# A change to a kernel

A Trainium2 kernel in Tile for eight cores. Each change is traced through the code before it is run; then its result is given, and at the end why.

## The inputs

From the reference program:

~~~python
D_MODEL = 2048
BATCH = 1
SEQ = 256
DEPTH = 1
MIX_WIDTH = D_MODEL
DA_WIDTH = MIX_WIDTH // 2
RW_WIDTH = MIX_WIDTH - DA_WIDTH
DA_HEADS = 8
DA_V_DIM = DA_WIDTH // DA_HEADS
DA_QK_DIM = DA_V_DIM // 2
RW_HEAD_SIZE = 64
RW_HEADS = RW_WIDTH // RW_HEAD_SIZE
RW_DECAY_LORA = 64
RW_A_LORA = 64
RW_GATE_LORA = 160
IN_COLS = 3 * DA_WIDTH + 3 * RW_WIDTH
Q_BLOCK = 128
N_GROUPS = 4
EXPERTS_PER_GROUP = 8
N_EXPERTS = N_GROUPS * EXPERTS_PER_GROUP
TOP_K_IN_GROUP = 2
D_EXPERT = 512
MOE_BLOCK = 128
NORM_EPS = 1e-6
LN_X_EPS = 64e-5
kernel_name = 'hybrid_diffattn_rwkv7_hmoe'
~~~

The reference program's inputs, by name, type and shape, before any split over the cores:

~~~text
x: bfloat16 [1, 256, 2048]
g_mix: bfloat16 [1, 2048]
w_in: bfloat16 [1, 2048, 6144]
w_out: bfloat16 [1, 2048, 2048]
da_lambda_q1: bfloat16 [1, 64]
da_lambda_k1: bfloat16 [1, 64]
da_lambda_q2: bfloat16 [1, 64]
da_lambda_k2: bfloat16 [1, 64]
da_subln_g: bfloat16 [1, 128]
rw_mu_x: bfloat16 [1, 3, 2048]
rw_mu_rkv: bfloat16 [1, 3, 1024]
rw_w0: bfloat16 [1, 1024]
rw_w1: bfloat16 [1, 2048, 64]
rw_w2: bfloat16 [1, 64, 1024]
rw_a0: bfloat16 [1, 1024]
rw_a1: bfloat16 [1, 2048, 64]
rw_a2: bfloat16 [1, 64, 1024]
rw_g1: bfloat16 [1, 2048, 160]
rw_g2: bfloat16 [1, 160, 1024]
rw_k_k: bfloat16 [1, 1024]
rw_k_a: bfloat16 [1, 1024]
rw_r_k: bfloat16 [1, 16, 64]
rw_ln_w: bfloat16 [1, 1024]
rw_ln_b: bfloat16 [1, 1024]
g_ffn: bfloat16 [1, 2048]
moe_w_group: bfloat16 [1, 2048, 4]
moe_b_group: bfloat16 [1, 4]
moe_w_expert: bfloat16 [1, 2048, 32]
moe_b_expert: bfloat16 [1, 4, 8]
moe_w_gate: bfloat16 [1, 32, 2048, 512]
moe_w_up: bfloat16 [1, 32, 2048, 512]
moe_w_down: bfloat16 [1, 32, 512, 2048]
g_final: bfloat16 [2048]
~~~

## The kernel

This version passes the check below. Parts that the changes do not touch are left out, as marked.

~~~python
import math
import numpy as np
import ml_dtypes
from concourse import mybir
import concourse.bass as bass
from concourse.masks import make_identity
BF = mybir.dt.bfloat16
F32 = mybir.dt.float32
F32R = mybir.dt.float32r
ALU = mybir.AluOpType
ACT = mybir.ActivationFunctionType
AX = mybir.AxisListType
GROUP = [list(range(8))]
DEPSYNC = mybir.DependencyInfo(mybir.DependencyClass.Sync, mybir.DependencyReason.DATA)
LAM_INIT = 0.8 - 0.6 * math.exp(0.0)
CH = 64
def input_shard_spec():
    E = ("core_a", "core_b", "hbm")
    return {
        "w_out": (None, None, E),
        "rw_w1": (None, None, E), "rw_a1": (None, None, E), "rw_g1": (None, None, E),
        "rw_w2": (None, None, E), "rw_a2": (None, None, E), "rw_g2": (None, None, E),
        "rw_mu_rkv": (None, None, E),
        "rw_w0": (None, E), "rw_a0": (None, E), "rw_k_k": (None, E), "rw_k_a": (None, E),
        "rw_ln_w": (None, E), "rw_ln_b": (None, E), "rw_r_k": (None, E, None),
        "g_ffn": (None, E), "g_final": (E,),
        "moe_w_group": (None, E, None), "moe_w_expert": (None, E, None),
# ... lines 28 to 30 left out
def _consts():
    p = np.arange(128)[:, None]
    f = np.arange(128)[None, :]
    same = (p // 64) == (f // 64)
# ... lines 35 to 45 left out
    cols += [c1, c2]
    cb = np.concatenate([c.astype(np.float32) for c in cols], axis=1).astype(ml_dtypes.bfloat16)
    al = np.zeros((8, 128, 256), np.float32)
    j = np.arange(256)[None, :]
    for c in range(8):
        d = (128 + np.arange(128)[:, None]) - j
        al[c] = np.where(d >= 0, -(2.0 ** -(c + 1)) * d, -1e30)
    return cb, al
def kernel(tc, ins, outs):
    nc = tc.nc
    V, S, P, T, D = nc.vector, nc.scalar, nc.gpsimd, nc.tensor, nc.sync
# ... lines 57 to 60 left out
    K = 1024
    Q, R1, RING, WK = 0, 32 * K, 84 * K, 148 * K
    class Place:
        def __init__(self, pool, segs):
            self.pool, self.segs, self.named = pool, [list(x) for x in segs], {}
        def tile(self, shape, dt, name, offset=None):
            nb = (int(np.prod(shape[1:])) * (2 if dt == BF else 4) + 31) // 32 * 32
            if offset is None and name in self.named:
                offset = self.named[name]
            if offset is None:
                seg = next(x for x in self.segs if x[0] + nb <= x[1])
                offset = seg[0]
                seg[0] += nb
                self.named[name] = offset
            return self.pool.tile(list(shape), dt, name=name, offset=offset)
    with tc.sbuf_pool(name="keep", bufs=1) as kp, tc.sbuf_pool(name="arena", bufs=1) as ar:
        pA_cm, pD_cm = tc.psum_pool(name="psA", bufs=6), tc.psum_pool(name="psD", bufs=2)
        pools = {"A": pA_cm.__enter__(), "D": pD_cm.__enter__()}
        ep = Place(ar, [])
        wk = Place(ar, [(WK, WK + 38 * K)])
        def ps(shape=(128, 512), dt=F32, w="A"):
            n = int(np.prod(shape[1:]))
            full = pools[w].tile([128, 512 if dt == F32 else 1024], dt, tag="bank", name="bank")
            ap = full[0:shape[0], 0:n]
            if len(shape) == 3:
                ap = ap.rearrange("p (a b) -> p a b", a=shape[1])
            elif len(shape) == 4:
                ap = ap.rearrange("p (a b c) -> p a b c", a=shape[1], b=shape[2])
            return ap
        idb_t = kp.tile([128, 128], BF, name="idb_t")
        idf_t = kp.tile([128, 128], F32, name="idf_t")
        idb, idf = idb_t[:], idf_t[:]
        for t_ in (idb, idf):
            P.memset(t_, 0.0)
            make_identity(nc, t_, nomemset=True)
        xt = ep.tile([128, 2, 2048], BF, name="xt", offset=RING + 32 * K)
        for b in range(2):
            D.dma_start(out=xt[:, b], in_=ins["x"][0, b * 128:(b + 1) * 128, :])
        gm = wk.tile([128, 16], BF, name="gm")
        S.dma_start(out=gm[:], in_=ins["g_mix"][0].rearrange("(p k) -> p k", p=128))
        mux = wk.tile([128, 3, 16], BF, name="mux")
        S.dma_start(out=mux[:], in_=ins["rw_mu_x"][0].rearrange("m (p k) -> p m k", p=128))
        lr = ep.tile([128, 16 * 36], BF, name="lr", offset=RING + 40 * K)
        l_w = lr[:, 0:128].rearrange("p (k c) -> p k c", k=16)
        l_a = lr[:, 128:256].rearrange("p (k c) -> p k c", k=16)
        l_g = lr[:, 256:576].rearrange("p (k c) -> p k c", k=16)
        S.dma_start(out=l_w, in_=ins["rw_w1"][0].rearrange("(p k) c -> p k c", p=128))
        S.dma_start(out=l_a, in_=ins["rw_a1"][0].rearrange("(p k) c -> p k c", p=128))
        S.dma_start(out=l_g, in_=ins["rw_g1"][0].rearrange("(p k) c -> p k c", p=128))
        S.preload_act_table_set("natural_log_exp_and_others")
        WB = RING + 48 * K
        wb = {q: ep.tile([128, 16, 128], BF, name=f"wb{q}", offset={3: R1, 4: R1 + 4 * K, 5: R1 + 8 * K, 0: WB, 1: WB + 4 * K, 2: WB + 8 * K}[q]) for q in (3, 4, 5, 0, 1, 2)}
        win = {q: ep.tile([128, 16, 128], F32R, name=f"win{q}", offset=o) for q, o in ((3, R1 + 28 * K), (4, R1 + 36 * K), (5, R1 + 44 * K), (0, Q + 16 * K), (1, Q + 24 * K))}
        win2_off = R1 + 36 * K
        def load_win(q):
            return D.dma_start(out=wb[q][:], in_=ins["w_in"][0].rearrange("(p k) c -> p k c", p=128)[:, :, bass.ds(pid * 128 + 1024 * q, 128)])
        load_win(3)
        cb = kp.tile([128, cb_np.shape[1]], BF, name="cb")
        D.dma_start(out=cb[:], in_=cb_d[:, :])
        load_win(4)
        load_win(5)
        pr = wk.tile([16, 128], BF, name="pr")
        P.memset(pr[:], 0.0)
        def load_pr():
            P.dma_start(out=pr[0:3, :], in_=ins["rw_mu_rkv"][0])
            for i, n in enumerate(("rw_w0", "rw_a0", "rw_k_k", "rw_k_a", "rw_ln_w", "rw_ln_b")):
                P.dma_start(out=pr[3 + i:4 + i, :], in_=ins[n][0:1, :])
            P.dma_start(out=pr[9:10, :], in_=ins["rw_r_k"][0].rearrange("h n -> (h n)").rearrange("(o n) -> o n", o=1))
        w2w = kp.tile([128, 128], BF, name="w2w")
        w2a = kp.tile([128, 128], BF, name="w2a")
        g2 = kp.tile([128, 2, 128], BF, name="g2")
        V.memset(w2w[:], 0.0)
        V.memset(w2a[:], 0.0)
        V.memset(g2[:], 0.0)
        D.dma_start(out=w2w[0:64, :], in_=ins["rw_w2"][0])
        D.dma_start(out=w2a[64:128, :], in_=ins["rw_a2"][0])
        D.dma_start(out=g2[0:80], in_=ins["rw_g2"][0].rearrange("(p two) c -> p two c", two=2))
        load_win(0)
        m_su = cb[:, 0:128]
        m_si = cb[:, 128:256]
        m_lev = [cb[:, 384 + 128 * i:512 + 128 * i] for i in range(6)]
        m_rank = cb[:, 1152:1280]
        eps_t = kp.tile([128, 6], F32, name="eps_t")
        for i, v in enumerate((1e-6, 64e-5, 0.0, 1.0, -0.5)):
            V.memset(eps_t[:, i:i + 1], v)
        eps6, eps_ln, one_b, mhalf = eps_t[:, 0:1], eps_t[:, 1:2], eps_t[:, 3:4], eps_t[:, 4:5]
        ones_t = kp.tile([128, 128], F32, name="ones_t")
        V.memset(ones_t[:], 1.0)
        ones = ones_t[:]
        onesb_t = kp.tile([128, 128], BF, name="onesb_t")
        V.memset(onesb_t[:], 1.0)
        onesb = onesb_t[:]
        iot_t = kp.tile([128, 64], F32, name="iot_t")
        P.iota(iot_t[:], pattern=[[1, 64]], base=0, channel_multiplier=0, allow_small_or_imprecise_dtypes=True)
        iot = iot_t[:]
        rev_t = kp.tile([128, 8], F32, name="rev_t")
        V.tensor_scalar(rev_t[:], iot[:, 0:8], -1.0, 8.0, op0=ALU.mult, op1=ALU.add)
        rev8 = rev_t[:]
        estk_t = wk.tile([128, 64], F32, name="estk_t")
        rst_t = wk.tile([128, 4, 64], F32, name="rst_t")
# ... lines 161 to 163 left out
        sc = wk.tile([128, 257], F32, name="sc")
        V.memset(sc[:, 0:1], 0.0)
        raws = [wk.tile([128, 257], F32, name=f"raw{i}") for i in range(3)]
        for t_ in raws:
            V.memset(t_[:, 0:1], 0.0)
        zwa = wk.tile([128, 256], F32, name="zwa")
        zg = wk.tile([128, 2, 256], F32, name="zg")
        V.memset(zg[:], 0.0)
        LW = ep.tile([128, 16, 128], F32R, name="LW", offset=R1 + 12 * K)
        zsrc = ep.tile([128, 16, 56], F32, name="zsrc", offset=R1 + 20 * K)
        P.memset(zsrc[:], 0.0)
        P.tensor_copy(LW[:, :, 72:128], zsrc[:])
        for j, (l, o, n) in enumerate(((l_w, 0, 8), (l_a, 8, 8), (l_g, 16, 20))):
            P.tensor_copy(LW[:, :, o:o + n], l)
            P.tensor_tensor(LW[:, :, 36 + o:36 + o + n], l, mux[:, j, :].unsqueeze(2).to_broadcast([128, 16, n]), op=ALU.mult)
        load_pr()
        AZ, RZ, BZ, KZ, VZ, YZ = (wk.tile([128, 4, 2, CH], F32, name=n) for n in ("AZ", "RZ", "BZ", "KZ", "VZ", "YZ"))
        qz = wk.tile([128, 2, 256], F32, name="qz")
        kd = wk.tile([128, 256], F32, name="kd")
        vd = ep.tile([128, 256], F32, name="vd", offset=R1 + 50 * K)
        vt = wk.tile([128, 2, 128], F32, name="vt")
        cfx = wk.tile([128, 3, 128], F32, name="cfx")
        P.tensor_copy(cfx[:, 1:3].rearrange("p a f -> p (a f)"), cb[:, 1280:1536])
        P.tensor_copy(cfx[:, 0], cb[:, 256:384])
        blk1, c1, c2 = cfx[:, 0], cfx[:, 1], cfx[:, 2]
        w2wf, w2af, g2f = (wk.tile(sh, F32, name=n) for n, sh in (("w2wf", [128, 128]), ("w2af", [128, 128]), ("g2f", [128, 2, 128])))
        P.tensor_copy(w2wf[:], w2w[:])
        P.tensor_copy(w2af[:], w2a[:])
        P.tensor_copy(g2f[:], g2[:])
        ENG = mybir.EngineType
        ms = tc.manual_schedule(engines={ENG.PE, ENG.Activation, ENG.DVE, ENG.Pool})
        ms.__enter__()
        gmf = wk.tile([128, 16], F32, name="gmf")
        V.tensor_copy(gmf[:], gm[:])
        XT = ep.tile([128, 16, 256], F32R, name="XT", offset=Q)
        ssx = wk.tile([128, 2], F32, name="ssx")
        junk = ep.tile([128, 2048], BF, name="junk", offset=RING + 44 * K)
        def evac(k, k4):
            kt = k4 * 4 + k
            if k4 % 2:
                S.activation(XT[:, kt, :], pts[k4][:, k, :], ACT.Copy, scale=gmf[:, kt:kt + 1])
            else:
                V.tensor_scalar(XT[:, kt, :], pts[k4][:, k, :], gmf[:, kt:kt + 1], None, op0=ALU.mult)
        ko = [4 * k4 + k for k in range(4) for k4 in range(4)]
        def mm(pp, w, i0, i1):
            for i in range(i0, i1):
                T.matmul(pp, lhsT=w[:, ko[i], :], rhs=XT[:, ko[i], :], start=(i == 0), stop=(i == 15))
        V.tensor_copy(win[3][:, 0:8], wb[3][:, 0:8])
        P.tensor_copy(win[3][:, 8:16], wb[3][:, 8:16])
        S.activation(junk[:], xt[:, 0, :], ACT.Square, accum_out=ssx[:, 0:1])
        pts = [ps((128, 4, 256), BF) for _ in range(4)]
        for b in range(2):
            for k4 in range(4):
                for k in range(4):
                    T.transpose(pts[k4][:, k, b * 128:(b + 1) * 128], xt[:, b, k4 * 4 + k::16], idb)
        for k in range(4):
            for k4 in range(4):
                evac(k, k4)
        S.activation(junk[:], xt[:, 1, :], ACT.Square, accum_out=ssx[:, 1:2])
        S.copy(win[4][:], wb[4][:])
        V.tensor_copy(win[5][:], wb[5][:])
        pr0 = ps((128, 256))
        pl = ps((128, 256))
        mm(pr0, win[3], 0, 16)
        mm(pl, LW, 0, 16)
        lnx = wk.tile([128, 2], F32, name="lnx")
        rsx = wk.tile([128, 2], F32, name="rsx")
        S.activation(lnx[:], ssx[:], ACT.Ln, bias=eps6, scale=1.0 / 2048)
        S.activation(rsx[:], lnx[:], ACT.Exp, scale=-0.5)
        dg = ep.tile([128, 2, 128], F32, name="dg", offset=RING + 60 * K)
        for b in range(2):
            V.tensor_scalar(dg[:, b, :], idf, rsx[:, b:b + 1], None, op0=ALU.mult)
        V.tensor_tensor(estk_t[:], idf[:, 0:64], idf[:, 64:128], op=ALU.add)
        estk = estk_t[:]
        prb = ps((128, 256))
        T.matmul(prb, lhsT=ones, rhs=dg[:].rearrange("p b c -> p (b c)"), start=True, stop=True)
        rbc = kp.tile([128, 256], F32, name="rbc")
        S.copy(rbc[:], prb)
        ppt = ps((128, 16), BF)
        T.transpose(ppt, pr[:], idb[0:16, 0:16])
        prm = kp.tile([128, 16], F32, name="prm")
        V.tensor_copy(prm[:], ppt)
        c_mu = [prm[:, i:i + 1] for i in range(3)]
        c_w0, c_a0 = prm[:, 3:4], prm[:, 4:5]
        c_kk, c_ka, c_lnw, c_lnb, c_rk = (prm[:, i:i + 1] for i in (5, 6, 7, 8, 9))
        omka = kp.tile([128, 1], F32, name="omka")
        V.tensor_scalar(omka[:], c_ka, -1.0, 1.0, op0=ALU.mult, op1=ALU.add)
        pp1 = ps((128, 256))
        V.tensor_tensor(sc[:, 1:257], pl, rbc[:], op=ALU.mult)
        pz = ps((128, 256))
        T.matmul(pz, lhsT=c1, rhs=sc[:, 1:257], start=True, stop=False)
        T.matmul(pz, lhsT=c2, rhs=sc[:, 0:256], start=False, stop=True)
        mm(pp1, win[4], 0, 16)
        zl = wk.tile([128, 256], F32, name="zl")
        ze = ep.tile([128, 256], F32, name="ze", offset=RING + 61 * K)
        V.tensor_scalar(ze[:], pz, -40.0, None, op0=ALU.max)
        V.tensor_scalar(ze[0:32, :], ze[0:32, :], 2.0, None, op0=ALU.mult)
        S.activation(ze[:], ze[:], ACT.Exp, scale=-1.0)
        S.copy(zl[32:64, :], pz[32:64, :])
        S.activation(ze[:], ze[:], ACT.Ln, bias=one_b)
        S.activation(zl[0:32, :], ze[0:32, :], ACT.Exp, scale=-1.0)
        S.activation(zl[64:96, :], ze[64:96, :], ACT.Exp, scale=-1.0)
        zl_done = V.tensor_scalar(zl[0:32, :], zl[0:32, :], 2.0, -1.0, op0=ALU.mult, op1=ALU.add)
        with tc.collective(replica_groups=GROUP, shared_outs=[zwa[:], zg[:]], sems=1) as cc:
            (recv,) = cc.sems
            inc = 0
            for dst, src in ((zwa[0:64, :], zl[0:8, :]), (zwa[64:128, :], zl[32:40, :]),
                             (zg[0:80, 0, :], zl[64:74, :]), (zg[0:80, 1, :], zl[74:84, :])):
                inc += cc.remote_dma_broadcast_einops(dst, src, remote_sem=recv, repeat="R p f -> S (R p) f")
            cc.wait_inc(recv, inc, acquire=[zwa[:], zg[:]])
        for t_ in (BZ, KZ, VZ, AZ, RZ):
            P.memset(t_[:], 0.0)
        P.memset(qz[:], 0.0)
        P.memset(YZ[:], 0.0)
        P.tensor_copy(win[0][:], wb[0][:])
        tc.add_manual_dep(load_win(1).ins, zl_done.ins.name, DEPSYNC, reason="the broadcast first")
        load_win(2)
        pr2 = wk.tile([4, 128], BF, name="pr2")
        V.memset(pr2[:], 0.0)
        D.dma_start(out=pr2[0:1, :], in_=ins["da_subln_g"][0:1, :])
        D.dma_start(out=pr2[1:3, :], in_=ins["g_ffn"][0].rearrange("(a n) -> a n", a=2))
        lamr = wk.tile([1, 4, 64], BF, name="lamr")
        for i, n in enumerate(("da_lambda_q1", "da_lambda_k1", "da_lambda_q2", "da_lambda_k2")):
            D.dma_start(out=lamr[:, i, :], in_=ins[n][0:1, :])
        alib = wk.tile([128, 256], F32, name="alib")
        D.dma_start(out=alib[:], in_=al_d[bass.ds(pid, 1)].rearrange("o p f -> (o p) f"))
        wo = kp.tile([128, 16, 256], BF, name="wo")
        D.dma_start(out=wo[:], in_=ins["w_out"][0].rearrange("(k p) c -> p k c", p=128))
        xs = kp.tile([128, 2, 256], BF, name="xs")
        D.dma_start(out=xs[:], in_=ins["x"][0].rearrange("(b p) c -> p b c", p=128)[:, :, bass.ds(pid * 256, 256)])
        wr = kp.tile([128, 2, 36], BF, name="wr")
        D.dma_start(out=wr[:, :, 0:4], in_=ins["moe_w_group"][0].rearrange("(a p) g -> p a g", p=128))
        D.dma_start(out=wr[:, :, 4:36], in_=ins["moe_w_expert"][0].rearrange("(a p) g -> p a g", p=128))
        grow = kp.tile([1, 512], BF, name="grow")
        D.dma_start(out=grow[:, 0:256], in_=ins["g_ffn"][0:1, :])
        D.dma_start(out=grow[:, 256:512], in_=ins["g_final"].rearrange("(o n) -> o n", o=1))
        brow = kp.tile([1, 36], BF, name="brow")
        D.dma_start(out=brow[:, 0:4], in_=ins["moe_b_group"][0:1, :])
        D.dma_start(out=brow[:, 4:36], in_=ins["moe_b_expert"][0].rearrange("g e -> (g e)").rearrange("(o n) -> o n", o=1))
        wdmas = []
        def load_piece(kind, e, off):
            w = ar.tile([128, 8192], BF, name=f"w{kind}{e}", offset=off)
            w = w.rearrange("p (k c) -> p k c", k=4 if kind == "d" else 16)
            if kind == "d":
                src = ins["moe_w_down"][0, e].rearrange("(k p) c -> p k c", p=128)
                parts = [(w[:, q], src[:, q]) for q in range(4)]
            else:
                src = ins["moe_w_gate" if kind == "g" else "moe_w_up"][0, e].rearrange("(k p) c -> p k c", p=128)
                parts = [(w[:, 4 * q:4 * q + 4], src[:, 4 * q:4 * q + 4]) for q in range(4)]
            for o, i in parts:
                dm = D.dma_start(out=o, in_=i)
                if len(wdmas) >= 2:
                    tc.add_manual_dep(dm.ins, wdmas[-2].ins.name, DEPSYNC, reason="pace")
# ... lines 317 to 320 left out
        for pr_ in range(2):
            for e in (2 * pr_, 2 * pr_ + 1):
                order += [("g", e), ("u", e)]
            order += [("d", 2 * pr_), ("d", 2 * pr_ + 1)]
        slots = [RING + 16 * K * i for i in range(4)] + [Q, Q + 16 * K, R1 + 36 * K, WK] + [RING + 16 * K * i for i in range(4)]
        def load_next(n):
            for _ in range(n):
                i = len(wseq)
                load_piece(*order[i], slots[i])
        load_next(3)
        def shifted(i, pp):
            raw = raws[i]
            V.tensor_tensor(raw[:, 1:257], pp, rbc[:], op=ALU.mult)
            df = wk.tile([128, 256], F32, name="df")
            V.tensor_tensor(df[:], raw[:, 0:256], raw[:, 1:257], op=ALU.subtract)
            o = wk.tile([128, 256], F32, name=f"rkv{i}")
            V.scalar_tensor_tensor(o[:], df[:], c_mu[i], raw[:, 1:257], op0=ALU.mult, op1=ALU.add)
            return o
        r_ = shifted(0, pr0)
        k_ = shifted(1, pp1)
        pp2 = ps((128, 256))
        mm(pp2, win[5], 0, 3)
        win[2] = ep.tile([128, 16, 128], F32R, name="win2", offset=win2_off)
        P.tensor_copy(win[1][:], wb[1][:])
        S.copy(win[2][:], wb[2][:])
        load_next(1)
        moff = [R1]
        m2off = [R1 + 22 * K]
        def wt(name, shape=(128, 256), dt=F32, at=None):
            nb = int(np.prod(shape[1:])) * (2 if dt == BF else 4)
            nb = (nb + 31) // 32 * 32
            o = moff[0] if at is None else at
            if at is None:
                moff[0] += nb
            return ep.tile(list(shape), dt, name=name, offset=o)
        def wt2(name, shape=(128, 256), dt=F32):
            nb = (int(np.prod(shape[1:])) * (2 if dt == BF else 4) + 31) // 32 * 32
            m2off[0] += nb
            return ep.tile(list(shape), dt, name=name, offset=m2off[0] - nb)
        da = {}
        def da_steps():
            for q in range(3):
                pq = ps((128, 256), w="D")
                for i in range(4):
                    mm(pq, win[q], 4 * i, 4 * i + 4)
                    yield
                if q == 0:
                    for j in range(2):
                        V.tensor_tensor(qz[64 * j:64 * j + 64, j, :], pq[64 * j:64 * j + 64, :], rbc[64 * j:64 * j + 64, :], op=ALU.mult)
                else:
                    V.tensor_tensor((kd if q == 1 else vd)[:], pq, rbc[:], op=ALU.mult)
            lam4 = wk.tile([1, 2, 64], F32, name="lam4")
            V.tensor_tensor(lam4[:], lamr[:, 0::2, :], lamr[:, 1::2, :], op=ALU.mult)
            lams = wk.tile([1, 2], F32, name="lams")
            V.tensor_reduce(lams[:], lam4[:], axis=AX.X, op=ALU.add)
            S.activation(lams[:], lams[:], ACT.Exp)
            lamn = wk.tile([1, 1], F32, name="lamn")
            V.tensor_tensor(lamn[:], lams[:, 1:2], lams[:, 0:1], op=ALU.subtract)
            V.tensor_scalar(lamn[:], lamn[:], -LAM_INIT, None, op0=ALU.add)
            ppt2 = ps((128, 4), BF, w="D")
            T.transpose(ppt2, pr2[:], idb[0:4, 0:4])
            prm2 = kp.tile([128, 4], F32, name="prm2")
            V.tensor_copy(prm2[:], ppt2)
            da["prm2"] = prm2
            plm = ps((128, 1), w="D")
            T.matmul(plm, lhsT=ones[0:1, :], rhs=lamn[:], start=True, stop=True)
            nlam = wk.tile([128, 1], F32, name="nlam")
            V.tensor_copy(nlam[:], plm)
            csub = wk.tile([128, 1], F32, name="csub")
            V.tensor_scalar(csub[:], prm2[:, 0:1], 1.0 - LAM_INIT, None, op0=ALU.mult)
            pvt = ps((128, 2, 128), w="D")
            for b in range(2):
                T.transpose(pvt[:, b], vd[:, b * 128:(b + 1) * 128], idf)
            S.copy(vt[:], pvt)
            yield
            aT = wt("aT", (128, 2, 256), at=da_off + 6144)
            smt = [wt(f"sm{qb}", (128, 2, 256), at=da_off + 2048 + 2048 * qb) for qb in range(2)]
            for qb in (1, 0):
                nk = 128 * (qb + 1)
                sm = smt[qb]
                mx = wk.tile([128, 2], F32, name=f"mx{qb}")
                zz = wk.tile([128, 2], F32, name=f"zz{qb}")
                for j in range(2):
                    psc = ps((128, 256), w="D")
                    T.matmul(psc[:, 0:nk], lhsT=qz[:, j, qb * 128:(qb + 1) * 128], rhs=kd[:, 0:nk], start=True, stop=True)
                    V.scalar_tensor_tensor(sm[:, j, 0:nk], psc[:, 0:nk], 0.125, alib[:, 256 - nk:256], op0=ALU.mult, op1=ALU.add)
                V.tensor_reduce(mx[:], sm[:, :, 0:nk], axis=AX.X, op=ALU.max, negate=True)
# ... lines 408 to 414 left out
            for qb in (1, 0):
                for kb in range(qb + 1):
                    pt = ps((128, 128), w="D")
                    T.transpose(pt, smt[qb][:, 0, kb * 128:(kb + 1) * 128], idf)
                    S.copy(aT[:, kb, qb * 128:(qb + 1) * 128], pt)
                yield
            po = ps((128, 256), w="D")
# ... lines 422 to 424 left out
            oda, osq = wt("oda", at=da_off + 8192), wt("osq", at=da_off + 9216)
            S.copy(oda[:], po)
            V.tensor_tensor(osq[:], oda[:], oda[:], op=ALU.mult)
            yield
            pos = ps((128, 256), w="D")
# ... lines 430 to 433 left out
            odh = wk.tile([128, 2, 256], BF, name="odh")
            S.copy(odh[:, 0], oda[:])
            V.tensor_tensor(odh[:, 1], oda[:], odh[:, 0], op=ALU.subtract)
            da["odh"] = odh
            yield
        steps = da_steps()
        def fill(n):
            for _ in range(n):
                next(steps, None)
        kk, sq, rn = wt("kk"), wt("sq"), wt("rn")
        S.activation(sq[:], k_[:], ACT.Square, scale=c_kk)
        mm(pp2, win[5], 3, 10)
        pss = ps((128, 256))
        T.matmul(pss, lhsT=blk1, rhs=sq[:], start=True, stop=True)
# ... lines 448 to 450 left out
        V.scalar_tensor_tensor(kk[:], k_[:], c_kk, rn[:], op0=ALU.mult, op1=ALU.mult)
        mm(pp2, win[5], 10, 16)
        fill(2)
        pwa = ps((128, 2, 256))
        T.matmul(pwa[:, 0], lhsT=w2wf[:], rhs=zwa[:], start=True, stop=True)
        T.matmul(pwa[:, 1], lhsT=w2af[:], rhs=zwa[:], start=True, stop=True)
        da_off = moff[0]
        sg2 = wt("sg2", (128, 2, 256))
# ... lines 459 to 476 left out
        def c4(ap):
            return ap.rearrange("p (c s) -> p c s", c=4)
        def f2(ap):
            return ap.rearrange("p h s -> p (h s)")
        hsl = [slice(0, 64), slice(64, 128)]
        AR = wt("AR", (128, 4, 2, CH))
        V.tensor_tensor(AR[:, :, 0], c4(kke[:]), c4(ecl[:]), op=ALU.mult)
        for h, sl in enumerate(hsl):
            V.tensor_tensor(BZ[sl, :, h, :], c4(bv[sl, :]), c4(encl[sl, :]), op=ALU.mult)
        V.tensor_tensor(AR[:, :, 1], c4(r_[:]), c4(ecl[:]), op=ALU.mult)
        for h, sl in enumerate(hsl):
            P.tensor_tensor(KZ[sl, :, h, :], c4(k2[sl, :]), c4(encl[sl, :]), op=ALU.mult)
        v_ = shifted(2, pp2)
        fill(10)
        load_next(2)
        RBT, AKT, RKT = wt("RBT", (128, 4, 128)), wt("AKT", (128, 4, 128)), wt("RKT", (128, 4, 128))
        pB, pK = ps((128, 4, 2, 64)), ps((128, 4, 2, 64))
        def products(zt, pp):
            for c in range(4):
                T.matmul(pp[:, c].rearrange("p a t -> p (a t)"), lhsT=f2(zt[:, c]), rhs=AR[:, c].rearrange("p a t -> p (a t)"), start=True, stop=True)
        products(BZ, pB)
        def expand(eng, dst, src, mask, cs=slice(0, 4)):
            n = cs.stop - cs.start
            return eng.tensor_tensor(dst.rearrange("p c (h t) -> p c h t", h=2), src[:, cs].unsqueeze(2).to_broadcast([128, n, 2, 64]),
                                     mask.rearrange("p (h t) -> p h t", h=2).unsqueeze(1).to_broadcast([128, n, 2, 64]), op=ALU.mult)
        lev_off = moff[0]
        NTc = wt("NTc", (128, 4, 64))
        ntl = [wt(f"ntl{i}", (128, 4, 128), F32R if i else F32) for i in range(6)]
        expand(V, ntl[0][:], pB[:, :, 0], m_lev[0])
        S.copy(NTc[:], pB[:, :, 0])
        expand(V, ntl[1][:], pB[:, :, 0], m_lev[1])
        DG = wt("DG", (128, 4, 128), at=da_off)
        for i in range(2, 6):
            expand(P, ntl[i][:], NTc, m_lev[i])
        for c in range(4):
            P.tensor_scalar(DG[:, c], idf, ecl[:, 64 * c + 63:64 * c + 64], None, op0=ALU.mult)
        fill(1)
        products(KZ, pK)
        for h, sl in enumerate(hsl):
            S.copy(VZ[sl, :, h, :], c4(v_[sl, :]))
            S.copy(AZ[sl, :, h, :], AR[sl, :, 0])
            S.copy(RZ[sl, :, h, :], AR[sl, :, 1])
        idbc = idb.unsqueeze(1).to_broadcast([128, 2, 128])
        st = []
        for hf in range(2):
            cs = slice(2 * hf, 2 * hf + 2)
            TT = wt(f"TT0_{hf}", (128, 2, 128), F32R)
            V.tensor_tensor(TT[:], ntl[0][:, cs], idbc, op=ALU.add)
# ... lines 525 to 527 left out
            TM = wt(f"TM0_{hf}", (128, 2, 128), F32R)
            V.tensor_tensor(TM[:], pt, idbc, op=ALU.add)
            st.append([TT, TM])
        WW = [wt(f"WW{hf}", (128, 2, 128), F32R) for hf in range(2)]
        TTn = [wt(f"TT1_{hf}", (128, 2, 128), F32R) for hf in range(2)]
        TMn = [wt(f"TM1_{hf}", (128, 2, 128), F32R) for hf in range(2)]
        TTL = wt("TTL", (128, 4, 128), at=R1 + 14 * K)
        BT, KT = wt("BT", (128, 4, 128)), wt("KT", (128, 4, 128))
        XX, Vt = wt("XX", (128, 4, 192)), wt("Vt", (128, 4, 64), at=R1 + 2 * K)
        def side_dve(i):
            if i < 4:
                pp, a, dst = ((pK, 0, AKT), (pB, 1, RBT), (pK, 1, RKT))[i - 1]
                expand(V, dst[:], pp[:, :, a], m_si if a else m_su)
        def side(i):
            if i == 1:
                pvt = ps((128, 4, 64))
                for c in range(4):
                    T.matmul(pvt[:, c], lhsT=f2(VZ[:, c]), rhs=estk, start=True, stop=True)
                S.copy(Vt[:], pvt)
            elif i in (2, 3, 4):
                src, dst = ((AZ, XX[:, :, 64:192]), (BZ, BT[:]), (KZ, KT[:]))[i - 2]
                pt = ps((128, 4, 128))
                for c in range(4):
                    if src is AZ:
                        T.transpose(pt[:, c], f2(src[:, c]), idf)
                    else:
                        T.matmul(pt[:, c], lhsT=f2(src[:, c]), rhs=DG[:, c], start=True, stop=True)
                S.copy(dst, pt)
            if i == 2:
                pak = ps((128, 4, 64))
                for c in range(4):
                    T.matmul(pak[:, c], lhsT=AKT[:, c], rhs=Vt[:, c], start=True, stop=True)
                S.copy(XX[:, :, 0:64], pak)
        for i in range(1, 6):
            last = i == 5
            for hf in range(2):
# ... lines 564 to 566 left out
                V.tensor_tensor(WW[hf][:], pwm, idbc, op=ALU.add)
            fill(1)
            side_dve(i)
            for hf in range(2):
                TT, TM = st[hf]
                W = WW[hf]
# ... lines 573 to 575 left out
                if last:
                    (S.copy if hf else V.tensor_copy)(TTL[:, 2 * hf:2 * hf + 2], pt2)
                    continue
                pt1 = ps((128, 2, 128))
                for c in range(2):
                    T.matmul(pt1[:, c], lhsT=TT[:, c], rhs=W[:, c], start=True, stop=True)
                S.copy(TMn[hf][:], pt1)
                (S.copy if hf else V.tensor_copy)(TTn[hf][:], pt2)
                st[hf] = [TTn[hf], TMn[hf]]
                TTn[hf], TMn[hf] = TT, TM
            side(i)
            fill(1)
        CG, AH, Bc = wt2("CG", (128, 4, 192)), wt2("AH", (128, 4, 256)), wt2("Bc", (128, 4, 64))
        m2off[0] = R1 + 35 * K
        for c in range(4):
            pcg = ps((128, 192))
            T.matmul(pcg, lhsT=TTL[:, c], rhs=XX[:, c], start=True, stop=True)
            (V.tensor_copy if c % 2 else S.copy)(CG[:, c], pcg)
        fill(2)
        Sb = wt("Sb", (128, 64), at=R1)
        for c in range(4):
            if c < 3:
                pb = ps((128, 64))
                T.matmul(pb, lhsT=KT[:, c], rhs=Vt[:, c], start=True, stop=False)
                T.matmul(pb, lhsT=BT[:, c], rhs=CG[:, c, 0:64], start=False, stop=True)
                S.copy((Bc[:, c] if c else Sb[:]), pb)
            if c:
                pah = ps((128, 2, 128))
# ... lines 604 to 606 left out
                if c < 3:
                    V.tensor_tensor(AH[:, c, 0:128], pah[:, 0], DG[:, c], op=ALU.add)
                V.tensor_tensor(AH[:, c, 128:256], pah[:, 1], f2(RZ[:, c]), op=ALU.add)
        fill(100)
        OD = ep.tile([128, 8, 2, 256], BF, name="OD", offset=R1 + 5 * K)
        odh = da["odh"]
# ... lines 613 to 623 left out
        def y_first(c):
            py = ps((128, 64), w="A" if c < 2 else "D")
            T.matmul(py, lhsT=RKT[:, c], rhs=Vt[:, c], start=True, stop=False)
            T.matmul(py, lhsT=RBT[:, c], rhs=CG[:, c, 0:64], start=False, stop=(c == 0))
            pys.append(py)
# ... lines 629 to 634 left out
        for c in range(4):
            if c:
                T.matmul(pys[c], lhsT=AH[:, c, 128:256], rhs=Ss[c - 1][:], start=False, stop=True)
            (V.tensor_copy if c % 2 else S.copy)(Yt[:, c], pys[c])
        pbo = ps((128, 256))
        T.matmul(pbo, lhsT=blk1, rhs=bo[:], start=True, stop=True)
        pg = ps((128, 256))
        for q in range(2):
            T.matmul(pg, lhsT=g2f[:, q], rhs=zg[:, q], start=(q == 0), stop=(q == 1))
        S.copy(gt[:], pg)
        mn, vr = wt2("mn", (128, 4)), wt2("vr", (128, 4))
        yc, y2 = wt2("yc", (128, 4, 64)), wt2("y2", (128, 4, 64))
# ... lines 647 to 653 left out
        V.tensor_scalar(bnv[:], bnv[:], c_lnb, None, op0=ALU.add)
        fill(3)
        for h, sl in enumerate(hsl):
            V.tensor_tensor(YZ[sl, :, h, :], yc[sl], vr[sl].unsqueeze(2).to_broadcast([64, 4, 64]), op=ALU.mult)
        pyc = ps((128, 4, 64))
        for c in range(4):
            T.matmul(pyc[:, c], lhsT=f2(YZ[:, c]), rhs=estk, start=True, stop=True)
        orw, orh = wt2("orw"), wt2("orh", (128, 2, 256), BF)
        V.scalar_tensor_tensor(orw[:], pyc.rearrange("p c s -> p (c s)"), c_lnw, bnv[:], op0=ALU.mult, op1=ALU.add)
        V.tensor_tensor(orw[:], orw[:], gt[:], op=ALU.mult)
        S.copy(orh[:, 0], orw[:])
        V.tensor_tensor(orh[:, 1], orw[:], orh[:, 0], op=ALU.subtract)
        OR = wt("OR", (128, 8, 2, 256), BF, at=lev_off)
        with tc.collective(replica_groups=GROUP, shared_outs=[OR[:]], sems=1) as cc:
# ... lines 668 to 670 left out
            cc.wait_inc(recv, inc, acquire=[OR[:]])
        load_next(2)
        ms.__exit__(None, None, None)
        phs = [ps((128, 256), w="D") for b in range(2)]
        for src, i0 in ((OD, 0), (OR, 8)):
            for b in range(2):
                for i in range(8):
                    for hl in range(2):
                        T.matmul(phs[b], lhsT=src[:, i, hl, b * 128:(b + 1) * 128], rhs=wo[:, i0 + i, :],
                                 start=(i0 == 0 and i == 0 and hl == 0), stop=(i0 == 8 and i == 7 and hl == 1))
        hs = kp.tile([128, 2, 256], F32, name="hs")
# ... lines 682 to 686 left out
        pools["A"] = pE_cm.__enter__()
        wk = Place(ar, [(WK + 16 * K, WK + 38 * K), (R1 + 33 * K, R1 + 36 * K)])
        HA_o, XE_o, DN_o, MO_o = R1, R1 + 8 * K, R1 + 8 * K + 8256, R1 + 16 * K + 8256
        def wt(name, shape=(128, 256), dt=F32):
            return wk.tile(list(shape), dt, name=name)
        pgr = ps((128, 512))
        T.matmul(pgr, lhsT=onesb[0:1, :], rhs=grow[:], start=True, stop=True)
        gbc = kp.tile([128, 2, 256], F32, name="gbc")
        S.copy(gbc[:].rearrange("p a f -> p (a f)"), pgr)
        pbr = ps((128, 36))
        T.matmul(pbr, lhsT=onesb[0:1, :], rhs=brow[:], start=True, stop=True)
        bbc = kp.tile([128, 36], F32, name="bbc")
        S.copy(bbc[:], pbr)
        wrf = kp.tile([128, 2, 36], F32, name="wrf")
        for a in range(2):
# ... lines 702 to 706 left out
        hT = wk.tile([128, 2, 256], F32, name="hT")
        S.copy(hT[:], pht.rearrange("p a b c -> p a (b c)"))
        lgs = wk.tile([128, 2, 37], F32, name="lgs")
        plg = ps((128, 2, 36))
# ... lines 711 to 714 left out
        hsq = wk.tile([128, 256], F32, name="hsq")
        for b in range(2):
            S.activation(hsq[:], hs[:, b], ACT.Square, accum_out=lgs[:, b, 36:37])
        hg = wk.tile([128, 2, 256], BF, name="hg")
        P.tensor_tensor(hg[:], hs[:], gbc[:, 0].unsqueeze(1).to_broadcast([128, 2, 256]), op=ALU.mult)
        LG = wk.tile([128, 8, 74], F32, name="LG")
        HA = wk.tile([128, 8, 512], BF, name="HA", offset=HA_o)
# ... lines 722 to 737 left out
        def bc(ap, n):
            return ap.unsqueeze(2).to_broadcast([128, 2, n])
        def first_argmax(x, n, nm):
            m, eq, m2 = wt(f"{nm}m", (128, 2)), wt(f"{nm}e", (128, 2, n)), wt(f"{nm}m2", (128, 2))
            V.tensor_reduce(m[:], x, axis=AX.X, op=ALU.max)
            V.tensor_tensor(eq[:], x, bc(m[:], n), op=ALU.is_equal)
            V.tensor_tensor(eq[:], eq[:], rev8[:, 0:n].unsqueeze(1).to_broadcast([128, 2, n]), op=ALU.mult)
            V.tensor_reduce(m2[:], eq[:], axis=AX.X, op=ALU.max)
            V.tensor_tensor(eq[:], eq[:], bc(m2[:], n), op=ALU.is_equal)
            return m, eq
# ... lines 748 to 792 left out
        Pg = wk.tile([128, 2, 4, 64], BF, name="Pg")
        Pw = wk.tile([128, 2, 4, 64], BF, name="Pw")
# ... lines 795 to 798 left out
        PT_ = wk.tile([128, 2, 256], BF, name="PT_")
        ppw = ps((128, 2, 2, 128), BF)
        for pr_ in range(2):
            for b in range(2):
                T.transpose(ppw[:, pr_, b], Pw[:, b, 2 * pr_:2 * pr_ + 2].rearrange("p e s -> p (e s)"), idb)
        S.copy(PT_[:], ppw.rearrange("p a b c -> p a (b c)"))
        XE = wk.tile([128, 16, 256], BF, name="XE", offset=XE_o)
        for k2_ in range(8):
# ... lines 807 to 813 left out
            else:
                S.copy(XE[:, 2 * k2_:2 * k2_ + 2], px)
        HD = wk.tile([128, 4, 4, 128], BF, name="HD")
        P.memset(HD[:], 0.0)
        DN = wk.tile([128, 2, 2048], BF, name="DN", offset=DN_o)
        sgs = [wk.tile([128, 4, 64], F32, name=f"sg{i}") for i in range(2)]
        load_next(4)
        for pr_ in range(2):
            for e in (2 * pr_, 2 * pr_ + 1):
# ... lines 823 to 836 left out
            for n in range(4):
                pd = ps((128, 512))
                i = 0
                for e in (2 * pr_, 2 * pr_ + 1):
                    for j in range(4):
                        T.matmul(pd, lhsT=HD[:, e, j, :], rhs=wseq["d", e][:, j, n * 512:(n + 1) * 512], start=(i == 0), stop=(i == 7))
                        i += 1
                (S.copy if n % 2 else V.tensor_copy)(DN[:, pr_, n * 512:(n + 1) * 512], pd)
        MO = wk.tile([128, 8, 2, 256], BF, name="MO", offset=MO_o)
        for n in range(4):
            for b in range(2):
                pm = ps((128, 2, 256))
                for pr_ in range(2):
                    T.matmul(pm.rearrange("p a f -> p (a f)"), lhsT=PT_[:, pr_, b * 128:(b + 1) * 128], rhs=DN[:, pr_, n * 512:(n + 1) * 512], start=(pr_ == 0), stop=(pr_ == 1))
                (S.copy if b else V.tensor_copy)(MO[:, 2 * n:2 * n + 2, b, :], pm)
        MR = wk.tile([128, 8, 512], BF, name="MR", offset=DN_o)
        with tc.collective(replica_groups=GROUP, shared_outs=[MR[:]], sems=1) as cc:
# ... lines 854 to 859 left out
        yf = wk.tile([128, 2, 256], F32, name="yf")
        V.tensor_tensor(yf[:], pf, hs[:], op=ALU.add)
        fin = wk.tile([128, 260], F32, name="fin")
# ... lines 863 to 865 left out
        FA = wk.tile([128, 8, 258], F32, name="FA", offset=XE_o)
# ... lines 867 to 874 left out
        OUT = wk.tile([128, 2, 8, 256], BF, name="OUT", offset=HA_o)
# ... lines 876 to 884 left out
~~~

## The check

Each version is built for the chip and then run in the instruction-level simulator with its race detector on. The run must end, and the outputs must be finite and agree with the reference within bounds. A version can fail by a data race, a semaphore race, a deadlock, NaN or inf, wrong values, a read of memory that it has not written, or a refusal by the build. The simulator fills memory that was never written with NaN and refuses most reads of bytes that still belong to an earlier tile. Tile gives a tile its slot at its first write; tiles of one tag take their slots in the order in which the code first writes them, while other ready work may be reordered; a deadlock over slots is found when the kernel is built.

## Change 1, to the kernel above

~~~diff
--- before.py
+++ after.py
@@ -111,7 +111,7 @@
         WB = RING + 48 * K
         wb = {q: ep.tile([128, 16, 128], BF, name=f"wb{q}", offset={3: R1, 4: R1 + 4 * K, 5: R1 + 8 * K, 0: WB, 1: WB + 4 * K, 2: WB + 8 * K}[q]) for q in (3, 4, 5, 0, 1, 2)}
         win = {q: ep.tile([128, 16, 128], F32R, name=f"win{q}", offset=o) for q, o in ((3, R1 + 28 * K), (4, R1 + 36 * K), (5, R1 + 44 * K), (0, Q + 16 * K), (1, Q + 24 * K))}
-        win2_off = R1 + 36 * K
+        win2_off = RING + 48 * K
         def load_win(q):
             return D.dma_start(out=wb[q][:], in_=ins["w_in"][0].rearrange("(p k) c -> p k c", p=128)[:, :, bass.ds(pid * 128 + 1024 * q, 128)])
         load_win(3)
@@ -122,10 +122,10 @@
         pr = wk.tile([16, 128], BF, name="pr")
         P.memset(pr[:], 0.0)
         def load_pr():
-            P.dma_start(out=pr[0:3, :], in_=ins["rw_mu_rkv"][0])
+            D.dma_start(out=pr[0:3, :], in_=ins["rw_mu_rkv"][0])
             for i, n in enumerate(("rw_w0", "rw_a0", "rw_k_k", "rw_k_a", "rw_ln_w", "rw_ln_b")):
-                P.dma_start(out=pr[3 + i:4 + i, :], in_=ins[n][0:1, :])
-            P.dma_start(out=pr[9:10, :], in_=ins["rw_r_k"][0].rearrange("h n -> (h n)").rearrange("(o n) -> o n", o=1))
+                D.dma_start(out=pr[3 + i:4 + i, :], in_=ins[n][0:1, :])
+            D.dma_start(out=pr[9:10, :], in_=ins["rw_r_k"][0].rearrange("h n -> (h n)").rearrange("(o n) -> o n", o=1))
         w2w = kp.tile([128, 128], BF, name="w2w")
         w2a = kp.tile([128, 128], BF, name="w2a")
         g2 = kp.tile([128, 2, 128], BF, name="g2")
@@ -135,7 +135,7 @@
         D.dma_start(out=w2w[0:64, :], in_=ins["rw_w2"][0])
         D.dma_start(out=w2a[64:128, :], in_=ins["rw_a2"][0])
         D.dma_start(out=g2[0:80], in_=ins["rw_g2"][0].rearrange("(p two) c -> p two c", two=2))
-        load_win(0)
+        load_pr()
         m_su = cb[:, 0:128]
         m_si = cb[:, 128:256]
         m_lev = [cb[:, 384 + 128 * i:512 + 128 * i] for i in range(6)]
@@ -176,20 +176,14 @@
         for j, (l, o, n) in enumerate(((l_w, 0, 8), (l_a, 8, 8), (l_g, 16, 20))):
             P.tensor_copy(LW[:, :, o:o + n], l)
             P.tensor_tensor(LW[:, :, 36 + o:36 + o + n], l, mux[:, j, :].unsqueeze(2).to_broadcast([128, 16, n]), op=ALU.mult)
-        load_pr()
         AZ, RZ, BZ, KZ, VZ, YZ = (wk.tile([128, 4, 2, CH], F32, name=n) for n in ("AZ", "RZ", "BZ", "KZ", "VZ", "YZ"))
         qz = wk.tile([128, 2, 256], F32, name="qz")
         kd = wk.tile([128, 256], F32, name="kd")
-        vd = ep.tile([128, 256], F32, name="vd", offset=R1 + 50 * K)
+        vd = ep.tile([128, 256], F32, name="vd", offset=RING + 62 * K)
         vt = wk.tile([128, 2, 128], F32, name="vt")
         cfx = wk.tile([128, 3, 128], F32, name="cfx")
-        P.tensor_copy(cfx[:, 1:3].rearrange("p a f -> p (a f)"), cb[:, 1280:1536])
-        P.tensor_copy(cfx[:, 0], cb[:, 256:384])
         blk1, c1, c2 = cfx[:, 0], cfx[:, 1], cfx[:, 2]
         w2wf, w2af, g2f = (wk.tile(sh, F32, name=n) for n, sh in (("w2wf", [128, 128]), ("w2af", [128, 128]), ("g2f", [128, 2, 128])))
-        P.tensor_copy(w2wf[:], w2w[:])
-        P.tensor_copy(w2af[:], w2a[:])
-        P.tensor_copy(g2f[:], g2[:])
         ENG = mybir.EngineType
         ms = tc.manual_schedule(engines={ENG.PE, ENG.Activation, ENG.DVE, ENG.Pool})
         ms.__enter__()
@@ -208,8 +202,7 @@
         def mm(pp, w, i0, i1):
             for i in range(i0, i1):
                 T.matmul(pp, lhsT=w[:, ko[i], :], rhs=XT[:, ko[i], :], start=(i == 0), stop=(i == 15))
-        V.tensor_copy(win[3][:, 0:8], wb[3][:, 0:8])
-        P.tensor_copy(win[3][:, 8:16], wb[3][:, 8:16])
+        P.tensor_copy(win[3][:, 0::2], wb[3][:, 0::2])
         S.activation(junk[:], xt[:, 0, :], ACT.Square, accum_out=ssx[:, 0:1])
         pts = [ps((128, 4, 256), BF) for _ in range(4)]
         for b in range(2):
@@ -220,12 +213,20 @@
             for k4 in range(4):
                 evac(k, k4)
         S.activation(junk[:], xt[:, 1, :], ACT.Square, accum_out=ssx[:, 1:2])
-        S.copy(win[4][:], wb[4][:])
-        V.tensor_copy(win[5][:], wb[5][:])
+        V.tensor_copy(win[3][:, 1::2], wb[3][:, 1::2])
+        P.tensor_copy(cfx[:, 1:3].rearrange("p a f -> p (a f)"), cb[:, 1280:1536])
+        P.tensor_copy(cfx[:, 0], cb[:, 256:384])
+        for t_ in (BZ, KZ, VZ, AZ, RZ):
+            P.memset(t_[:], 0.0)
+        P.memset(qz[:], 0.0)
+        P.memset(YZ[:], 0.0)
+        P.tensor_copy(w2wf[:], w2w[:])
+        P.tensor_copy(w2af[:], w2a[:])
+        P.tensor_copy(g2f[:], g2[:])
         pr0 = ps((128, 256))
         pl = ps((128, 256))
+        mm(pl, LW, 0, 16)
         mm(pr0, win[3], 0, 16)
-        mm(pl, LW, 0, 16)
         lnx = wk.tile([128, 2], F32, name="lnx")
         rsx = wk.tile([128, 2], F32, name="rsx")
         S.activation(lnx[:], ssx[:], ACT.Ln, bias=eps6, scale=1.0 / 2048)
@@ -237,6 +238,7 @@
         estk = estk_t[:]
         prb = ps((128, 256))
         T.matmul(prb, lhsT=ones, rhs=dg[:].rearrange("p b c -> p (b c)"), start=True, stop=True)
+        V.tensor_copy(win[4][:], wb[4][:])
         rbc = kp.tile([128, 256], F32, name="rbc")
         S.copy(rbc[:], prb)
         ppt = ps((128, 16), BF)
@@ -254,6 +256,7 @@
         T.matmul(pz, lhsT=c1, rhs=sc[:, 1:257], start=True, stop=False)
         T.matmul(pz, lhsT=c2, rhs=sc[:, 0:256], start=False, stop=True)
         mm(pp1, win[4], 0, 16)
+        S.copy(win[5][:, 0:8], wb[5][:, 0:8])
         zl = wk.tile([128, 256], F32, name="zl")
         ze = ep.tile([128, 256], F32, name="ze", offset=RING + 61 * K)
         V.tensor_scalar(ze[:], pz, -40.0, None, op0=ALU.max)
@@ -271,12 +274,8 @@
                              (zg[0:80, 0, :], zl[64:74, :]), (zg[0:80, 1, :], zl[74:84, :])):
                 inc += cc.remote_dma_broadcast_einops(dst, src, remote_sem=recv, repeat="R p f -> S (R p) f")
             cc.wait_inc(recv, inc, acquire=[zwa[:], zg[:]])
-        for t_ in (BZ, KZ, VZ, AZ, RZ):
-            P.memset(t_[:], 0.0)
-        P.memset(qz[:], 0.0)
-        P.memset(YZ[:], 0.0)
-        P.tensor_copy(win[0][:], wb[0][:])
-        tc.add_manual_dep(load_win(1).ins, zl_done.ins.name, DEPSYNC, reason="the broadcast first")
+        tc.add_manual_dep(load_win(0).ins, zl_done.ins.name, DEPSYNC, reason="the broadcast first")
+        load_win(1)
         load_win(2)
         pr2 = wk.tile([4, 128], BF, name="pr2")
         V.memset(pr2[:], 0.0)
@@ -288,7 +287,8 @@
         alib = wk.tile([128, 256], F32, name="alib")
         D.dma_start(out=alib[:], in_=al_d[bass.ds(pid, 1)].rearrange("o p f -> (o p) f"))
         wo = kp.tile([128, 16, 256], BF, name="wo")
-        D.dma_start(out=wo[:], in_=ins["w_out"][0].rearrange("(k p) c -> p k c", p=128))
+        dwo = D.dma_start(out=wo[:], in_=ins["w_out"][0].rearrange("(k p) c -> p k c", p=128))
+        tc.add_manual_dep(dwo.ins, zl_done.ins.name, DEPSYNC, reason="the broadcast first")
         xs = kp.tile([128, 2, 256], BF, name="xs")
         D.dma_start(out=xs[:], in_=ins["x"][0].rearrange("(b p) c -> p b c", p=128)[:, :, bass.ds(pid * 256, 256)])
         wr = kp.tile([128, 2, 36], BF, name="wr")
@@ -336,14 +336,12 @@
             o = wk.tile([128, 256], F32, name=f"rkv{i}")
             V.scalar_tensor_tensor(o[:], df[:], c_mu[i], raw[:, 1:257], op0=ALU.mult, op1=ALU.add)
             return o
+        S.copy(win[5][:, 8:16], wb[5][:, 8:16])
         r_ = shifted(0, pr0)
         k_ = shifted(1, pp1)
         pp2 = ps((128, 256))
+        P.tensor_copy(win[0][:], wb[0][:])
         mm(pp2, win[5], 0, 3)
-        win[2] = ep.tile([128, 16, 128], F32R, name="win2", offset=win2_off)
-        P.tensor_copy(win[1][:], wb[1][:])
-        S.copy(win[2][:], wb[2][:])
-        load_next(1)
         moff = [R1]
         m2off = [R1 + 22 * K]
         def wt(name, shape=(128, 256), dt=F32, at=None):
@@ -486,9 +484,9 @@
         V.tensor_tensor(AR[:, :, 1], c4(r_[:]), c4(ecl[:]), op=ALU.mult)
         for h, sl in enumerate(hsl):
             P.tensor_tensor(KZ[sl, :, h, :], c4(k2[sl, :]), c4(encl[sl, :]), op=ALU.mult)
+        P.tensor_copy(win[1][:], wb[1][:])
         v_ = shifted(2, pp2)
-        fill(10)
-        load_next(2)
+        fill(2)
         RBT, AKT, RKT = wt("RBT", (128, 4, 128)), wt("AKT", (128, 4, 128)), wt("RKT", (128, 4, 128))
         pB, pK = ps((128, 4, 2, 64)), ps((128, 4, 2, 64))
         def products(zt, pp):
@@ -510,7 +508,9 @@
             expand(P, ntl[i][:], NTc, m_lev[i])
         for c in range(4):
             P.tensor_scalar(DG[:, c], idf, ecl[:, 64 * c + 63:64 * c + 64], None, op0=ALU.mult)
-        fill(1)
+        win[2] = ep.tile([128, 16, 128], F32R, name="win2", offset=win2_off)
+        P.tensor_copy(win[2][:], wb[2][:])
+        fill(4)
         products(KZ, pK)
         for h, sl in enumerate(hsl):
             S.copy(VZ[sl, :, h, :], c4(v_[sl, :]))
@@ -585,6 +585,8 @@
                 TTn[hf], TMn[hf] = TT, TM
             side(i)
             fill(1)
+            if i == 3:
+                load_next(3)
         CG, AH, Bc = wt2("CG", (128, 4, 192)), wt2("AH", (128, 4, 256)), wt2("Bc", (128, 4, 64))
         m2off[0] = R1 + 35 * K
         for c in range(4):
~~~

### Trace

1. Hunks in diff order.
 - `win2_off` goes from `R1 + 36 * K` to `RING + 48 * K`.
 - `load_pr` moves from the P queue to D, and is called earlier in place of `load_win(0)`.
 - `vd` moves to `RING + 62 * K`. The casts into `cfx`, `w2wf`, `w2af`, `g2f` leave the unscheduled part.
 - `win[3]` is cast as even k on P and odd k on V.
 - Those casts and the memsets of `BZ, KZ, VZ, AZ, RZ, qz, YZ` now stand before `pr0`. `mm(pl)` precedes `mm(pr0)`.
 - `win[4]` is cast on V after `prb`, and `win[5]` in two halves on S.
 - `load_win(0)` now waits on `zl_done`, `load_win(1)` loses its manual dependency, and `dwo` gains one.
 - `win[0]` is cast before the first `mm(pp2)`, `win[1]` before `v_`, and `win[2]` on P after `DG`.
 - The fills change from 2, 10, 1 to 2, 2, 4. `load_next(1)` and `load_next(2)` become `load_next(3)` after `i == 3`.

2. Byte map. K = 1024, Q = 0, R1 = 32K, RING = 84K, WK = 148K. From RING: xt 32..40K, lr from 40K (1152 bytes), junk 44..48K, wb0 48..52K, wb1 52..56K, wb2 56..60K, dg 60..61K, ze 61..62K, new vd 62..63K. The new win2 is 16·128·4 = 8K, so 48..56K, exactly over wb0 and wb1. It does not touch wb2, its own source. vd clears ze by ending and starting at 62K.

3. Is wb0 or wb1 still needed when win2 is first written? Both readers, `P.tensor_copy(win[0][:], wb[0][:])` and `P.tensor_copy(win[1][:], wb[1][:])`, precede `P.tensor_copy(win[2][:], wb[2][:])` in the code and on Pool. Tile adds the semaphore wait for the release. No later line reads either tile. Closed by those lines.

4. `load_pr` on D: does it race the memset of `pr`? `P.memset(pr[:], 0.0)` is traced earlier, so each DMA waits on it. Rows are 0..2, 3..8 and 9, with no row repeated. The DMAs need HWDGE-legal work: `pr` is BF and an HWDGE DMA may not cast. The Trainium skill's DMA page ties casts to GpSimd. The other weight vectors, such as `g_mix`, are loaded into BF on S or D. The input dtype of these rows is produced by the same setup, and `rw_w2` goes into BF on D beside them. The transpose `ppt` reads `pr` later.

5. `win[3]`: P writes k = 0,2,…,14 and V writes 1,3,…,15. `ko` starts 0,4,8,12,1 and covers all 16, so every k read has a writer. The slices step along the free dimension only, and both operands are in SBUF. wb3 at R1..4K is next overwritten by `kk`, which is written after `k_`. Closed.

6. Moved setup writes. The first reader of `c1`, `c2` is the `pz` matmul, and P writes `cfx` before it. `w2wf` and `w2af` are first read by `pwa`. `qz` is zeroed whole, then V fills the diagonal blocks when q0 is evacuated. `BZ` gets V writes and `KZ` P writes, both after `kke` and `k2`. `VZ, AZ, RZ` get S writes later still. All follow their memsets in trace order. Nothing here depends on the broadcast, so placing it before the collective leaves no missing wait.

7. PSUM pool A has 6 banks. First-write order is now pts0..3, pl, pr0, prb, ppt, pz, pp1. The first six fill the pool. prb, ppt, pz, pp1 take the four banks of `pts`, whose last reads are the evacs already issued. pp2 can then take prb (freed by `S.copy(rbc[:], prb)`), ppt or pl. Does the pl/pr0 swap create a cycle? pr0 stays held until `shifted(0, pr0)`, as its release does not feed any earlier tile. No cycle.

8. `win[4]` on V is written before `mm(pp1, win[4], 0, 16)`. `win[5]` halves: 0:8 on S after that mm, 8:16 on S before `r_`. `mm(pp2, win[5], 0, 3)` reads k = 0, 4, 8, and both halves precede it. wb5 sits at R1+8..12K. Is it overwritten while waiting? The `wt` tiles start only after `moff = [R1]`, which follows both copies. wb4 at R1+4..8K is likewise read first.

9. DMA order. `load_win(0)` waits on `zl_done`, a V instruction that needs win4, lr, cb and x data but not wb0. `dwo` waits the same way and feeds only the late output matmul. No cycle appears. `load_win(1)` has no earlier occupant at 52..56K, so losing its dependency changes timing only. The Trainium skill's DMA page says one queue does not order completions, yet each reader waits on its own DMA's semaphore.

10. Generator count. Calls 1..4 are q0, 5..8 q1, 9..12 q2. Call 13 writes `vd`, transposes it and writes `vt`. Call 14 begins the scores.
 - `fill(2)`: calls 1, 2, reading win0, which P cast before them.
 - New `fill(2)`: calls 3, 4. `win[1]` is cast just before.
 - `fill(4)`: calls 5..8, reading win1. `win[2]` is cast before them too.
 - i=1: calls 9, 10. i=2: 11, 12. i=3: 13, 14.
 So `win[2]` exists before call 9. Lines 459 to 476 are left out, and a fill there could bring call 5 before the cast of win1. The old total 2+10+1 = 13 matches the generator with none, but this is not proof.

11. `load_next(3)` after i=3 takes indices 3, 4, 5: RING+48K, Q, Q+16K. At 48..64K lie win2 (last read call 12), wb2 (P cast), dg, ze and vd (last read call 13). XT at Q was last read in call 12, after all of `pp2`. win0 was last read in call 4 and win1 in call 8. All are traced earlier, so the DMAs wait on them. Totals: 3+3+2+4 = 12, the length of `order` and of `slots`.

12. Later DA buffers. sm0, sm1, aT occupy da_off+2K..8K, oda and osq da_off+8K..10K, with da_off = R1+3K, so R1+5..13K. They are now written later. Does a tile placed meanwhile collide? Vt is R1+2..3K, DG R1+3..5K, TTL R1+14..16K, Sb at R1, and CG, AH, Bc R1+22..30K. None meets R1+5..13K. `OD` at R1+5K follows `fill(100)`, which drains the generator before `odh = da["odh"]`. The remaining `fill(3)` is harmless because of `next(steps, None)`.

13. PSUM pool D, 2 banks. q0's bank is read in call 5, before q1's first matmul, and q1's in call 9. In call 13 `pq`, `ppt2`, `plm`, `pvt` are each evacuated before the second next one is written. The `y_first` D tiles come after `fill(100)`. The slower pace strands no bank. The engine orders also agree: P casts win1 before T's call 5, and nothing P does up to there waits on calls 5 or later.

14. Forecast. No printed line gives a fault. The riskiest new access is `win[2]` over wb0 and wb1, together with the weight piece at RING+48K over win2 and vd. It is closed by the Pool order of the three casts and by call 13 falling inside i=3 before `load_next(3)`. The remaining doubt is a fill in left-out lines. A pass is expected.

Verdict before the run: it passes the check (chance of passing: 86 in 100).

### Result

The version passed the check.

## Why change 1 passed

A near version deadlocked:

~~~text
concourse.bass_interp.DeadlockException: Deadlock detected!
Tile HD_1269 (needed by I-1270, InstMemset from kernel.py::820) is waiting for a slot of tag 'offset=179840 bytes=4096 bufs=1 align_bytes=32' of pool 'arena' (bufs=1); live tiles on the bytes of that tag's free slots: alib_400, g2f_219, lamr_395, pr2_391.
Tile TM0_0_595 (needed by I-596, InstTensorTensor from kernel.py::530) is waiting for a slot of tag 'offset=69632 bytes=1024 bufs=1 align_bytes=32' of pool 'arena' (bufs=1); live tiles on the bytes of that tag's free slots: win2_446.
[cut]
~~~

From that version to this one:

~~~diff
--- before.py
+++ after.py
@@ -112,5 +112,5 @@
         wb = {q: ep.tile([128, 16, 128], BF, name=f"wb{q}", offset={3: R1, 4: R1 + 4 * K, 5: R1 + 8 * K, 0: WB, 1: WB + 4 * K, 2: WB + 8 * K}[q]) for q in (3, 4, 5, 0, 1, 2)}
         win = {q: ep.tile([128, 16, 128], F32R, name=f"win{q}", offset=o) for q, o in ((3, R1 + 28 * K), (4, R1 + 36 * K), (5, R1 + 44 * K), (0, Q + 16 * K), (1, Q + 24 * K))}
-        win2_off = R1 + 36 * K
+        win2_off = RING + 48 * K
         def load_win(q):
             return D.dma_start(out=wb[q][:], in_=ins["w_in"][0].rearrange("(p k) c -> p k c", p=128)[:, :, bass.ds(pid * 128 + 1024 * q, 128)])
@@ -180,5 +180,5 @@
         qz = wk.tile([128, 2, 256], F32, name="qz")
         kd = wk.tile([128, 256], F32, name="kd")
-        vd = ep.tile([128, 256], F32, name="vd", offset=R1 + 50 * K)
+        vd = ep.tile([128, 256], F32, name="vd", offset=RING + 62 * K)
         vt = wk.tile([128, 2, 128], F32, name="vt")
         cfx = wk.tile([128, 3, 128], F32, name="cfx")
@@ -343,5 +343,4 @@
         P.tensor_copy(win[0][:], wb[0][:])
         mm(pp2, win[5], 0, 3)
-        win[2] = ep.tile([128, 16, 128], F32R, name="win2", offset=win2_off)
         moff = [R1]
         m2off = [R1 + 22 * K]
@@ -510,6 +509,6 @@
         for c in range(4):
             P.tensor_scalar(DG[:, c], idf, ecl[:, 64 * c + 63:64 * c + 64], None, op0=ALU.mult)
+        win[2] = ep.tile([128, 16, 128], F32R, name="win2", offset=win2_off)
         P.tensor_copy(win[2][:], wb[2][:])
-        load_next(1)
         fill(4)
         products(KZ, pK)
@@ -588,5 +587,5 @@
             fill(1)
             if i == 3:
-                load_next(2)
+                load_next(3)
         CG, AH, Bc = wt2("CG", (128, 4, 192)), wt2("AH", (128, 4, 256)), wt2("Bc", (128, 4, 64))
         m2off[0] = R1 + 35 * K
~~~

The risky place is the late `win[2]`. Its matmuls are calls 9 to 12 of `da_steps`, inside trips i=1 and i=2, by the printed fills. With R1 = 32768, the near version's `win2_off = R1 + 36 * K` is byte 69632, exactly the offset where the message has `TM0_0_595` waiting on `win2_446`. `TM0_0` is written before the i loop, and that loop's PE work needs it. The last reads of `win[2]` stand behind that work on PE. So the tile cannot be released: a cycle. The HD wait is likely a consequence, since Pool's later memset waits for tiles whose readers are also stuck.

`win2_off = RING + 48 * K` puts the tile on 48..56K of RING, over `wb0` and `wb1`, both already cast by Pool, where no `wt` tile is shown. The weight piece for those bytes also covers the new `vd`, first written in call 13, and it moved too, into `load_next(3)` after i=3, past that call. The kernel before the change had the same R1 offset, but `fill(2)` and `fill(10)` finished all 12 calls before `TM0_0`.

Moving `vd` likely removes a second cycle (not run alone): counting from `TM0_0`, `XX` falls on R1+49..52K, over the old R1+50K. It is written at i=2 and read after the loop, while `vd` is written in call 13.

The rule is from the message and Tile's slot allocation: a slot must not wait on a reader queued behind its own user.

On a chip. No chip run of this version is shown, and a pass in the simulator leaves that open.

The trace in hindsight. One detail is false: step 5 says `wb3` is next overwritten by `kk`, but `sq`, the second `wt` tile at R1+1..2K, is written first. It reads `k_`, so it too comes after the casts, and the step's conclusion stands. Steps 3, 10 and 11 carried the forecast: the `wb0` and `wb1` casts precede `win[2]`, calls 9 to 12 end at i=2, and `load_next(3)` follows call 13. Never examined was why the old places fail: no step placed `TM0_0` at R1+36K or `XX` over the old `vd`. Step 10 flagged possible fills in left-out lines, and step 4 assumed the parameter dtypes; the pass settles both for the simulator. Step 12 lists only tiles placed later; the life of earlier tiles on R1+5..13K depends on left-out lines, as does its da_off of R1+3K, and the pass shows no conflict there.

To carry over. When a tile's use is moved later in a manually scheduled kernel, check which tiles are first written on its bytes in between, and whether its last reader stands behind their users on the same engine queue. Where a DMA reuses its new bytes and that DMA's own readers come later still, trace the DMA after the tile's first write, as here for `vd`.
